# A change to a kernel

A Trainium2 kernel in Tile for eight cores. Each change is traced through the code before it is run; then its result is given, and at the end why.

## The inputs

From the reference program:

~~~python
D_MODEL = 1024
BATCH = 1
SEQ = 1024
DEPTH = 2
HEAD_DIM = 64
A_HEADS = 6
A_NOPE = 64
A_ROPE = 32
A_V = 64
Q_LORA = 768
KV_LORA = 256
ROPE_THETA = 10000.0
B_HEADS = 6
DILATED_PATTERNS = ((128, 1), (512, 4), (2048, 16))
C_HEADS = 4
IDX_HEADS = 8
IDX_DIM = 64
TOPK_MAX = 256
Q_BLOCK = 128
A_WIDTH = A_HEADS * A_V
B_WIDTH = B_HEADS * HEAD_DIM
C_WIDTH = C_HEADS * HEAD_DIM
MIX_WIDTH = A_WIDTH + B_WIDTH + C_WIDTH
N_ALIBI = B_HEADS + C_HEADS
SPLIT_SIZES = (Q_LORA, KV_LORA, A_ROPE,
               B_WIDTH, B_WIDTH, B_WIDTH,
               C_WIDTH, C_WIDTH, C_WIDTH,
               IDX_HEADS * IDX_DIM, IDX_DIM, IDX_HEADS,
               MIX_WIDTH)
IN_WIDTH = sum(SPLIT_SIZES)
SPLIT_POINTS = [int(v) for v in np.cumsum(SPLIT_SIZES)[:-1]]
ALPHA = (2 * DEPTH) ** 0.25
BETA = (8 * DEPTH) ** -0.25
kernel_name = "hybrid_mla_dilated_dsa_deepnorm"
F32 = jnp.float32
_drawn_inputs = setup_float32
def setup_float32(seed: int = 0) -> dict:
    key = jax.random.key(0)
    ks = jax.random.split(key, 14)
    nrm = jax.random.normal
    return {
        "x": nrm(ks[0], (BATCH, SEQ, D_MODEL), F32),
        "c": nrm(ks[1], (BATCH, D_MODEL), F32),
        "w_ada": nrm(ks[2], (DEPTH, D_MODEL, 3 * D_MODEL), F32) * (0.1 * D_MODEL ** -0.5),
        "b_ada": nrm(ks[3], (DEPTH, 3 * D_MODEL), F32) * 0.02,
        "w_in": nrm(ks[4], (DEPTH, D_MODEL, IN_WIDTH), F32) * D_MODEL ** -0.5,
        "q_norm_g": 1.0 + 0.02 * nrm(ks[5], (DEPTH, Q_LORA), F32),
        "kv_norm_g": 1.0 + 0.02 * nrm(ks[6], (DEPTH, KV_LORA), F32),
        "w_uq": nrm(ks[7], (DEPTH, Q_LORA, A_HEADS * (A_NOPE + A_ROPE)), F32) * Q_LORA ** -0.5,
        "w_uk": nrm(ks[8], (DEPTH, KV_LORA, A_HEADS * A_NOPE), F32) * KV_LORA ** -0.5,
        "w_uv": nrm(ks[9], (DEPTH, KV_LORA, A_HEADS * A_V), F32) * KV_LORA ** -0.5,
        "w_out": nrm(ks[10], (DEPTH, MIX_WIDTH, D_MODEL), F32) * (BETA * MIX_WIDTH ** -0.5),
        "ln_g": 1.0 + 0.02 * nrm(ks[11], (DEPTH, D_MODEL), F32),
        "ln_b": 0.02 * nrm(ks[12], (DEPTH, D_MODEL), F32),
    }
def setup_float32(seed=0):
    import zlib
    import numpy as np
    out = dict(_drawn_inputs(seed))
    spreads = {}
    factors = {'b_ada': 6.647, 'q_norm_g': 8.0, 'kv_norm_g': 8.0, 'w_uq': 2.985, 'w_uk': 3.328}
    for name, (base, spread) in spreads.items():
        noise = np.random.default_rng([zlib.crc32(name.encode()), seed]).standard_normal(out[name].shape)
        drawn = base * np.exp(spread * noise) if base else spread * noise
        out[name] = __import__('jax').numpy.asarray(drawn.astype(out[name].dtype))
    for name, factor in factors.items():
        out[name] = (out[name] * factor).astype(out[name].dtype)
    return out
def setup_inputs():
    return {k: jnp.asarray(v).astype(jnp.bfloat16) for k, v in setup_float32(0).items()}
~~~

## The kernel

This version passes the check below. Parts that the changes do not touch are left out, as marked.

~~~python
import math
from contextlib import ExitStack
from concourse.libnrt import PhysicalAddress, get_dma_mask_from_physical, logical_to_physical_core_id
import numpy as np
import ml_dtypes
import concourse.bass as bass
from concourse import mybir
F32 = mybir.dt.float32
F16 = mybir.dt.float16
BF16 = mybir.dt.bfloat16
OP = mybir.AluOpType
ACTF = mybir.ActivationFunctionType
AX = mybir.AxisListType
ALPHA = 4.0 ** 0.25
ASC = 96.0 ** -0.5
SLOPES = [2.0 ** (-8.0 * i / 10) for i in range(1, 11)]
GROUPS = [list(range(8))]
NBIS = 10
# ... lines 19 to 25 left out
def _tables():
    S = 1024
# ... lines 28 to 33 left out
    cm = np.where(dist >= 0, 0.0, -1e30).astype(ml_dtypes.bfloat16).reshape(8, 128, S)
    def btab(d, slope, neg):
        mult = ((d >= 0) & (d <= 128)) * 1.0 + ((d >= 0) & (d <= 512) & (d % 4 == 0)) + ((d >= 0) & (d % 16 == 0))
# ... lines 37 to 44 left out
    fl = np.zeros((8, 128, 8), np.float32)
# ... lines 46 to 55 left out
def kernel(tc, ins, outs):
# ... lines 57 to 61 left out
    t_cm = nc.inline_tensor(cm_np, "t_cm")
# ... lines 63 to 67 left out
    with ExitStack() as st:
        cpool = st.enter_context(tc.sbuf_pool(name="const", bufs=1))
        wpool = st.enter_context(tc.sbuf_pool(name="w", bufs=7))
        w1 = st.enter_context(tc.sbuf_pool(name="w1", bufs=1))
        gp = st.enter_context(tc.sbuf_pool(name="gath", bufs=1))
        ap1 = st.enter_context(tc.sbuf_pool(name="act1", bufs=1))
        ap2 = st.enter_context(tc.sbuf_pool(name="act2", bufs=2))
        sm = st.enter_context(tc.sbuf_pool(name="small", bufs=3))
        s4 = st.enter_context(tc.sbuf_pool(name="small4", bufs=5))
        psS = st.enter_context(tc.psum_pool(name="psS", bufs=2))
        psT = st.enter_context(tc.psum_pool(name="psT", bufs=2))
        psM = st.enter_context(tc.psum_pool(name="psM", bufs=2))
        mm = nc.tensor.matmul
        def S_tile():
            return psS.tile([128, 1024], F32, name="S", tag="S")
        def T_tile(dt=F16, w=1024):
            return psT.tile([128, w], dt, name="T", tag="T")
        def M_tile():
            return psM.tile([128, 512], F32, name="M", tag="M")
        def core_slice(t):
            return t[bass.ds(pid, 1), :, :].rearrange("o p n -> (o p) n")
# ... lines 89 to 103 left out
        CH = {
# ... lines 105 to 108 left out
        ORDER = ["x1", "x0", "ckv", "cq0", "cq1", "kb", "vb", "qb", "kc", "vc", "qc", "g0", "g1", "g2"]
        def after(tile_, src):
            if src is None:
                nc.gpsimd.memset(tile_, 0.0)
            else:
                nc.scalar.copy(tile_, src)
        def load_w(l, d=None, names=ORDER, gates={}):
            d = {} if d is None else d
            for n in names:
                c0, n_ = CH[n]
                w = wpool.tile([128, 8, 384], BF16, name="wc", tag="wc")
                if n in gates:
                    after(w[0:1, 0, 0:1], gates[n])
                nc.sync.dma_start(out=w[:, :, 0:n_], in_=ins["w_in"][l, :, c0:c0 + n_].rearrange("(k p) n -> p k n", p=128))
                d[n] = w
                if n == "x0" and l == 0:
                    cs_ = cpool.tile([128, 32], F32, name="cs")
                    nc.sync.dma_start(out=cs_[:], in_=core_slice(t_cs))
                    d["cs"] = cs_
# ... lines 128 to 140 stand in the diff
            wo = w1.tile([128, 8, 1024], BF16, name="wo", tag="wo")
            after(wo[0:1, 0, 0:1], gate)
# ... lines 143 to 148 stand in the diff
        idb = cpool.tile([128, 128], BF16, name="idb")
        nc.vector.tensor_copy(idb[:], idf[:])
        idh = cpool.tile([128, 128], F16, name="idh")
        nc.vector.tensor_copy(idh[:], idf[:])
        ones = cpool.tile([128, 128], F32, name="ones")
        nc.vector.memset(ones[:], 1.0)
        mhalf = cpool.tile([128, 1], F32, name="mhalf")
# ... lines 156 to 159 left out
        iot = cpool.tile([128, 8], F32, name="iot")
# ... lines 161 to 163 left out
        nc.tensor.transpose(vt[:], vecb[:], idb[0:48, 0:48])
        vec = cpool.tile([128, 48], F32, name="vec")
        nc.vector.tensor_copy(vec[:], vt[:])
        sc_t = cpool.tile([128, 8], F32, name="sc_t")
        nc.scalar.activation(sc_t[:], vec[:, 0:8], ACTF.Tanh, scale=0.5)
        nc.vector.tensor_scalar(sc_t[:], sc_t[:], 0.5, 0.5, OP.mult, OP.add)
        nc.vector.tensor_mul(sc_t[:], sc_t[:], vec[:, 0:8])
# ... lines 171 to 177 stand in the diff
                    mm(pm[:, j, :], wada[l][:, k, j * 128:(j + 1) * 128], sc2[:, k, :], start=(k == 0), stop=(k == 7))
            me = cpool.tile([128, 3], F32, name="mod_me%d" % l)
# ... lines 180 to 189 stand in the diff
            if l == 1:
                t = cpool.tile([128, 8], F32, name="lnmod")
                nc.vector.tensor_mul(t[:], vec[:, 38:46], m[:, 8:16])
# ... lines 193 to 207 stand in the diff
            nc.sync.dma_start(out=nd[:], in_=core_slice(t_nd))
            nc.sync.dma_start(out=fl[:], in_=core_slice(t_fl))
        fl = cpool.tile([128, 8], F32, name="fl")
        tb1 = cpool.tile([128, 1024], F32, name="tb1")
        tb2 = cpool.tile([128, 2560], F16, name="tb2")
        nd = cpool.tile([128, 1024], F16, name="nd")
# ... lines 214 to 219 left out
        mK1 = gp.tile([128, 8, 2, 128], F16, name="mK1", tag="mK1")
        mQ1 = gp.tile([128, 8, 2, 128], F16, name="mQ1", tag="mQ1")
        krp = ap1.tile([128, 1, 96], F16, name="krp", tag="krp")
# ... lines 223 to 228 left out
        for l in range(2):
            full_lo = l == 0
            mc = modc[l]
            hf = ap2.tile([128, 8, 128], F32, name="hf", tag="Sm")
            hh = ap1.tile([128, 8, 128], F16, name="hh", tag="hh")
            hl = ap1.tile([128, 8, 128], BF16, name="hl", tag="hl")
# ... lines 235 to 246 left out
            for k in range(2):
                ks = slice(k * 4, k * 4 + 4)
                (nc.vector if k == 0 else nc.gpsimd).tensor_tensor(hl[:, ks, :], hf[:, ks, :], hh[:, ks, :], OP.subtract)
            def gt_(shape, name, dt=F16):
                return gp.tile(shape, dt, name=name, tag=name)
            mi = gt_([128, 128], "mi")
# ... lines 253 to 264 stand in the diff
                    mm(o, h[:, k, :], w[:, k, c0:c0 + n], start=(i == 0), stop=(i == len(steps) - 1))
            def col_proj(o, wf, lo=False):
                steps = [(hh, k) for k in range(8)] + ([(hl, k) for k in range(8)] if lo else [])
                for i, (h, k) in enumerate(steps):
                    mm(o, wf(k), h[:, k, :], start=(i == 0), stop=(i == len(steps) - 1))
            def rope(dst, src, nh, eng=nc.vector):
                t1 = ap1.tile([128, 6, 32], F32, name="rp1", tag="rp1")
# ... lines 272 to 281 left out
            def v3(t):
                return t[:].rearrange("p (a b) -> p a b", b=128)
            up = W["up"]
            sh = ap1.tile([128, 3, 128], F16, name="sh", tag="sh")
            sl = ap1.tile([128, 3, 128], F16, name="sl", tag="sl")
            def stg(ps_, scale, eng=nc.vector):
                nc.scalar.mul(sh[:], ps_[:, 0:3, :], scale)
                if eng is nc.gpsimd:
                    sf = ap1.tile([128, 3, 128], F32, name="sf", tag="th")
                    nc.scalar.mul(sf[:], ps_[:, 0:3, :], scale)
                    nc.gpsimd.tensor_tensor(sl[:], sf[:], sh[:], OP.subtract)
# ... lines 293 to 302 stand in the diff
            def send_a2a(i, g, m):
                if len(g.shape) == 4:
                    ga, ma = g[:].rearrange("p r a b -> p r (a b)"), m[:].rearrange("p r a b -> p r (a b)")
                else:
                    ga, ma = g[:], m[:]
                cc.remote_dma_broadcast_einops(ga, ma, remote_sem=cc.sems[i], rearrange="R p S f -> S p R f")
                cc.wait_inc(cc.sems[i], 16, acquire=[g[:]])
            w = W["x1"]
            pk = M_tile()
            col_proj(pk[0:64, 0:128], lambda k: w[:, k, 256:320], lo=full_lo)
# ... lines 313 to 318 stand in the diff
            nc.vector.tensor_copy(wi[:], pw[:, 0:8])
            qiT = ap1.tile([128, 4, 128], F16, name="qiT", tag="qiT")
            pk = M_tile()
            for t in range(4):
                ww = W["x0"] if t < 2 else W["x1"]
                col_proj(v3(pk)[:, t, :], lambda k: ww[:, k, (t % 2) * 128:(t % 2) * 128 + 128], lo=full_lo)
            nc.scalar.copy(qiT[:], v3(pk))
# ... lines 326 to 362 stand in the diff
                for c_ in (ck_h, ck_l):
                    for k in range(2):
                        mm(pkn[:, t, :], up[:, 6 + k, t * 128:(t + 1) * 128], c_[:, k, :], start=(i == 0), stop=(i == 3))
                        i += 1
            stg(pkn, 1.0)
            nc.gpsimd.tensor_copy(mK1[0:64, 0:6:2, 0, :], sh[0:64, :, :])
            nc.vector.tensor_copy(mK1[0:64, 1:6:2, 0, :], sh[64:128, :, :])
            nc.gpsimd.tensor_copy(mK1[0:64, 0:6:2, 1, :], sh[0:64, :, :])
            nc.vector.tensor_copy(mK1[0:64, 1:6:2, 1, :], sh[64:128, :, :])
            nc.vector.tensor_copy(mK1[64:128, 0:6:2, 0, :], sl[0:64, :, :])
            nc.gpsimd.tensor_copy(mK1[64:128, 1:6:2, 0, :], sl[64:128, :, :])
            pv = M_tile()
            i = 0
            for c_ in (ck_h, ck_l):
                for k in range(2):
# ... lines 378 to 409 stand in the diff
            thr = sm.tile([128, 1], F32, name="thr", tag="thr")
            nc.vector.tensor_max(mx[:], mx2[:, 0:1], mx2[:, 1:2])
            nc.vector.tensor_tensor(mn[:], mn2[:, 0:1], mn2[:, 1:2], OP.min)
            nc.vector.tensor_sub(rng[:], mx[:], mn[:])
            nc.vector.tensor_scalar(rng[:], rng[:], 1.001, 1e-30, OP.mult, OP.add)
            nc.vector.scalar_tensor_tensor(mn[:], rng[:], -0.0005, mn[:], OP.mult, OP.add)
            stp = sm.tile([128, NBIS + 1], F32, name="stp", tag="stp")
            for k in range(NBIS + 1):
                nc.gpsimd.tensor_scalar(stp[:, k:k + 1], rng[:], 2.0 ** -(k + 1), 0.0, OP.mult, OP.add)
# ... lines 419 to 424 stand in the diff
            for i in range(2):
                p_ = M_tile()
                row_proj(p_[:, 0:384], W["cq%d" % i], 0, 384, lo=True)
                nc.scalar.activation(junk[:, 0:384], p_[:, 0:384], ACTF.Square, accum_out=ss2[:, i:i + 1])
                nc.scalar.copy(cqs[:, i * 384:(i + 1) * 384], p_[:, 0:384])
            ssq = sm.tile([128, 1], F32, name="ssq", tag="ssq")
            nc.gpsimd.tensor_tensor(ssq[:], ss2[:, 0:1], ss2[:, 1:2], OP.add)
            rq = rstd_of(ssq[:], 768, 1e-6, "q", nc.gpsimd)
            nc.vector.scalar_tensor_tensor(cqs[:], cqs[:], rq[:], gq[:], OP.mult, OP.mult)
            def put_b(name, m1, j, scale):
                pk = M_tile()
# ... lines 436 to 446 left out
            pv = M_tile()
# ... lines 448 to 458 left out
            nc.scalar.copy(cq_h[:], ptf[:, 0:6, :])
            nc.vector.tensor_sub(cq_l[:], ptf[:, 0:6, :], cq_h[:])
            put_b("qb", mQ1, 1, -0.125)
            pr_ = M_tile()
            for k in range(6):
                mm(pr_[:, 0:192].rearrange("p (h b) -> p h b", b=32), cq_h[:, k, :], up[:, k, :].rearrange("p (h b) -> p h b", b=96)[:, :, 64:96], start=(k == 0), stop=(k == 5))
# ... lines 465 to 470 stand in the diff
                for c_ in (cq_h, cq_l):
                    for k in range(6):
                        mm(pqn[:, t, :], upn[:, k, t * 128:(t + 1) * 128], c_[:, k, :], start=(i == 0), stop=(i == 11))
                        i += 1
            pt = T_tile()
            for h in range(6):
                nc.tensor.transpose(pt[0:96, h * 128:(h + 1) * 128], qrp[:, h, :], idh[:])
            nc.scalar.copy(mQ1[64:96, 0:6, 1, :], v3(pt)[64:96, 0:6, :])
            stg(pqn, -ASC, nc.gpsimd)
            nc.gpsimd.tensor_copy(mQ1[0:64, 0:6:2, 0, :], sh[0:64, :, :])
            nc.scalar.copy(mQ1[0:64, 1:6:2, 0, :], sh[64:128, :, :])
            nc.scalar.copy(mQ1[64:128, 0:6:2, 0, :], sh[0:64, :, :])
            nc.gpsimd.tensor_copy(mQ1[64:128, 1:6:2, 0, :], sh[64:128, :, :])
            nc.gpsimd.tensor_copy(mQ1[0:64, 0:6:2, 1, :], sl[0:64, :, :])
# ... lines 485 to 497 stand in the diff
                load_w(0, W, ORDER[12:], {"g1": None})
            load_w_late(l, W, None)
            qcT = ap1.tile([128, 2, 128], F16, name="qcT", tag="qcT")
            pk = M_tile()
# ... lines 502 to 507 stand in the diff
                wada.append(wada1)
                nc.sync.dma_start(out=wada1[:], in_=ins["w_ada"][1].rearrange("(k p) n -> p k n", p=128))
                Wn = load_w(1)
            cnt = sm.tile([128, NBIS], F32, name="cnt", tag="cnt")
            dd = sm.tile([128, 1], F32, name="dd", tag="dd")
            junk8 = ap1.tile([128, 1024], BF16, name="junk8", tag="junk8")
            for k in range(NBIS):
# ... lines 515 to 556 stand in the diff
            yT = ap1.tile([128, 8, 128], F16, name="yT", tag="yT")
            so = [None]
            wo16 = W["wo"][:].bitcast(F16)
            def mk1(b):
                def scores(o, r0, r1):
# ... lines 562 to 568 stand in the diff
                off = sum((2 * v + 2) * 128 for v in range(u))
# ... lines 570 to 577 stand in the diff
                def scores(o, r0, r1):
                    mm(o, qcT[b0:b0 + 64, h // 2, :], gcv[b0:b0 + 64, r0:r1, (h // 2) * 128:(h // 2) * 128 + 128], start=True, stop=False)
# ... lines 580 to 586 stand in the diff
            ctx = [{} for _ in range(N)]
            def st_s(i):
                nb, scores, mask, vfn, store = units[i]
                S = ctx[i]["S"] = S_tile()
                for r0 in range(0, nb, 4):
                    r1 = min(nb, r0 + 4)
                    scores(v3(S)[:, r0:r1, :], r0, r1)
            def st_max(i):
                nb, scores, mask, vfn, store = units[i]
                wd = nb * 128
                Sm = ctx[i]["Sm"] = ap2.tile([128, 1024], F32, name="Sm", tag="Sm")
                mx_ = ctx[i]["mx"] = sm.tile([128, 1], F32, name="mxh", tag="mxh")
                nc.vector.tensor_tensor_reduce(Sm[:, 0:wd], ctx[i]["S"][:, 0:wd], mask(), 1.0, 3e38, OP.add, OP.min, mx_[:])
            def st_exp(i):
                wd = units[i][0] * 128
                P = ctx[i]["P"] = ap2.tile([128, 1024], F16, name="P", tag="P")
                rs = ctx[i]["rs"] = s4.tile([128, 1], F32, name="rs", tag="rs")
                nc.scalar.activation(P[:, 0:wd], ctx[i]["Sm"][:, 0:wd], ACTF.Exp, bias=ctx[i]["mx"][:], scale=-1.0, accum_out=rs[:])
            def st_t(i):
                pt = ctx[i]["pt"] = T_tile()
                for r in range(units[i][0]):
                    nc.tensor.transpose(pt[:, r * 128:(r + 1) * 128], ctx[i]["P"][:, r * 128:(r + 1) * 128], idh[:])
            def st_ev(i, eng):
                wd = units[i][0] * 128
                PT = ctx[i]["PT"] = ap2.tile([128, 1024], F16, name="PT", tag="Pt")
                if eng is nc.scalar:
                    nc.scalar.copy(PT[:, 0:wd], ctx[i]["pt"][:, 0:wd])
                else:
                    nc.vector.tensor_copy(PT[:, 0:wd], ctx[i]["pt"][:, 0:wd])
            def st_o(i):
                nb, scores, mask, vfn, store = units[i]
                o = ctx[i]["o"] = M_tile()
# ... lines 619 to 627 stand in the diff
                    nc.tensor.transpose(pt[:, k * 128:(k + 1) * 128], y[:, k * 128:(k + 1) * 128], idh[:])
                nc.scalar.copy(yT[:, k0:k1, :], v3(pt)[:, k0:k1, :])
                if so[0] is None:
                    so[0] = S_tile()
                for half in range(2):
# ... lines 633 to 638 stand in the diff
            cco_cm = tc.collective(replica_groups=GROUPS, shared_outs=[or1[:], or2[:]], sems=2)
            cc = cco_cm.__enter__()
            kqv = KQ[:].rearrange("p (u b) a f -> p u b a f", b=2)
            for u in range(4):
                nc.gpsimd.tensor_scalar(qsel[:, u, :], kqv[:, u, 0, 1, :], fl[0:64, 2 * u:2 * u + 1], 1.0, OP.mult, OP.mult)
                nc.gpsimd.tensor_scalar(qa[:, u, :], kqv[:, u, 1, 1, :], fl[0:64, 2 * u + 1:2 * u + 2], 1.0, OP.mult, OP.mult)
            nc.gpsimd.tensor_tensor(qsel[:], qsel[:], qa[:], OP.add)
            st_s(0)
            for i in range(N + 3):
# ... lines 648 to 651 left out
                if 0 <= i - 3 < N:
                    if i - 3 == N - 1:
                        orv = or2[:].rearrange("p (a b) f -> p a b f", b=2)
                        nc.gpsimd.tensor_tensor(o2[:], orv[:, :, 0, :], orv[:, :, 1, :], OP.add)
                        nc.gpsimd.tensor_tensor(yv[:, 8:12, :], o2[:], gv[:, 8:12, :], OP.mult)
                        y_out(0, 6)
                    st_o(i - 3)
                if i < N:
                    st_max(i)
                if 0 <= i - 2 < N:
                    st_ev(i - 2, nc.vector if i % 2 else nc.scalar)
                if i < N:
# ... lines 664 to 673 stand in the diff
                    send_a2a(1, or2, os2)
                    cco_cm.__exit__(None, None, None)
                    nc.gpsimd.tensor_tensor(yv[:, 0:8, :], or1[:], gv[:, 0:8, :], OP.mult)
# ... lines 677 to 683 stand in the diff
            for half in range(2):
                hs = slice(half * 512, half * 512 + 512)
                nc.vector.scalar_tensor_tensor(z[:, hs], so[0][:, hs], 1.0, ax[:, hs], OP.mult, OP.add, accum_out=sz[:, half:half + 1])
                nc.scalar.activation(zj[:, hs], z[:, hs], ACTF.Square, accum_out=sz[:, 2 + half:3 + half])
            mean = sm.tile([128, 1], F32, name="mean", tag="mean")
            var = sm.tile([128, 1], F32, name="var", tag="var")
# ... lines 690 to 695 left out
            if l == 0:
                for half in range(2):
                    hs = slice(half * 512, half * 512 + 512)
                    nc.vector.tensor_scalar(z[:, hs], z[:, hs], mean[:], rl_[:], OP.subtract, OP.mult)
                xsrc = z
                ln0 = (W["lng"], W["lnb"])
                W = Wn
            else:
                xo = ap1.tile([128, 1024], BF16, name="xo", tag="junk8")
                for half in range(2):
                    hs = slice(half * 512, half * 512 + 512)
                    nc.vector.scalar_tensor_tensor(z[:, hs], z[:, hs], mean[:], W["lng"][:, hs], OP.subtract, OP.mult)
                for half in range(2):
                    hs = slice(half * 512, half * 512 + 512)
                    nc.vector.scalar_tensor_tensor(xo[:, hs], z[:, hs], rl_[:], W["lnb"][:, hs], OP.mult, OP.add)
                ev = w1.tile([128, 8, 1024], BF16, name="ev", tag="wo")
                with tc.collective(replica_groups=GROUPS, shared_outs=[ev[:]], sems=2) as cc:
                    for arm in tc.SwitchCoreId([mybir.EngineType.Pool]):
# ... lines 714 to 717 left out
                        for half in range(2):
                            hs = slice(half * 512, half * 512 + 512)
                            cc.remote_dma(ev[:, rank, hs], xo[:, hs], remote_sem=cc.sems[half], pid=pa.pnc, routing_id=pa.rid, dma_engine_mask=mask)
                        if rank == 0:
                            total = sum(bin(get_dma_mask_from_physical(logical_to_physical_core_id(arm.logical + r, arm.node_id_4), dst)).count("1") for r in range(8))
                            for half in range(2):
                                cc.wait_inc(cc.sems[half], total, acquire=[ev[:, :, half * 512:half * 512 + 512]])
                with tc.If(pid == 0):
                    for half in range(2):
                        hs = slice(half * 512, half * 512 + 512)
                        nc.sync.dma_start(out=out[0, :, hs].rearrange("(r p) f -> p r f", p=128), in_=ev[:, :, hs])
~~~

## The check

Each version is built for the chip and then run in the instruction-level simulator with its race detector on. The run must end, and the outputs must be finite and agree with the reference within bounds. A version can fail by a data race, a semaphore race, a deadlock, NaN or inf, wrong values, a read of memory that it has not written, or a refusal by the build. The simulator fills memory that was never written with NaN and refuses most reads of bytes that still belong to an earlier tile. Tile gives a tile its slot at its first write; tiles of one tag take their slots in the order in which the code first writes them, while other ready work may be reordered; a deadlock over slots is found when the kernel is built. The race detector takes semaphore waits and drains, with what follows from them, as order. Queue order serves between TensorE's matmuls and transposes, except in the row-tile case below; on another engine it does not order a compute instruction's write after an earlier compute instruction's read, whatever the distance. It also counts as data races, when nothing orders them, two engines on one PSUM bank and 32-partition quadrant, reads included; two matmuls from different row tiles of one tiling mode into one bank and quadrant; and two Pool instructions in which different Q7 cores both read or both write the same 16 partitions, the cores being counted from each operand's start partition. A wait on an engine's compute instruction covers its earlier compute instructions. Most reads of SBUF or PSUM bytes last written under another tensor's name are refused, padding included.

## Change 1, to the kernel above

~~~diff
--- before.py
+++ after.py
@@ -128,13 +128,14 @@
                 if n == "ckv":
                     up = d["up"] = w1.tile([128, 10, 576], BF16, name="wup", tag="wup")
                     if "up" in gates:
-                        after(up[0:1, 0, 0:1], gates["up"])
                         after(up[0:1, 6, 0:1], gates["up"])
                         after(up[0:1, 8, 0:1], gates["up"])
                     nc.sync.dma_start(out=up[:, 6:8, 0:384], in_=ins["w_uk"][l].rearrange("(k p) n -> p k n", p=128))
                     nc.sync.dma_start(out=up[:, 8:10, 0:384], in_=ins["w_uv"][l].rearrange("(k p) n -> p k n", p=128))
                 if n == "cq1":
                     up = d["up"]
+                    if n in gates:
+                        after(up[0:1, 0, 0:1], None)
                     nc.sync.dma_start(out=up[:, 0:6, :], in_=ins["w_uq"][l].rearrange("(k p) n -> p k n", p=128))
             return d
         def load_w_late(l, d, gate):
@@ -143,6 +144,7 @@
             nc.sync.dma_start(out=wo[:], in_=ins["w_out"][l].rearrange("(k p) n -> p k n", p=128))
             lng = w1.tile([128, 1024], BF16, name="lng", tag="lng")
             lnb = w1.tile([128, 1024], BF16, name="lnb", tag="lnb")
+            after(lnb[0:1, 0:1], None)
             nc.sync.dma_start(out=lng[:], in_=ins["ln_g"][l:l + 1, :].to_broadcast([128, 1024]))
             nc.sync.dma_start(out=lnb[:], in_=ins["ln_b"][l:l + 1, :].to_broadcast([128, 1024]))
             d.update(wo=wo, lng=lng, lnb=lnb)
@@ -171,7 +173,13 @@
         sc2 = cpool.tile([128, 8, 2], F16, name="sc2")
         nc.vector.tensor_copy(sc2[:, :, 0], sc_t[:])
         nc.vector.tensor_sub(sc2[:, :, 1], sc_t[:], sc2[:, :, 0])
-        def calc_mod(l):
+        def open_exchange(l):
+            gi, gcv, K1, Q1, KQ, V = [gp.tile(sh_, F16, name=n_, tag=n_) for n_, sh_ in (
+                ("gi", [128, 8, 128]), ("gcv", [128, 8, 512]), ("K1", [128, 8, 2, 128]), ("Q1", [128, 8, 2, 128]), ("KQ", [64, 8, 2, 128]), ("V", [128, 8, 128]))]
+            ma = cpool.tile([128, 8, 3], F32, name="mod_all%d" % l)
+            cm = tc.collective(replica_groups=GROUPS, shared_outs=[gi[:], gcv[:], K1[:], Q1[:], KQ[:], V[:], ma[:]], sems=7)
+            return cm, cm.__enter__(), ma, (gi, gcv, K1, Q1, KQ, V)
+        def calc_mod(l, cc, ma):
             pm = psM.tile([128, 3, 2], F32, name="pm", tag="M")
             for j in range(3):
                 for k in range(8):
@@ -180,10 +188,8 @@
             mt = cpool.tile([128, 3], F32, name="mod_t%d" % l)
             nc.vector.tensor_add(mt[:], pm[:, :, 0], vec[:, 8 + 3 * l:11 + 3 * l])
             nc.vector.tensor_add(me[:], mt[:], pm[:, :, 1])
-            ma = cpool.tile([128, 8, 3], F32, name="mod_all%d" % l)
-            with tc.collective(replica_groups=GROUPS, shared_outs=[ma[:]], sems=1) as cc:
-                cc.remote_dma_broadcast_einops(ma[:], me[:], remote_sem=cc.sems[0], repeat="R p f -> S p R f")
-                cc.wait_inc(cc.sems[0], 16, acquire=[ma[:]])
+            cc.remote_dma_broadcast_einops(ma[:], me[:], remote_sem=cc.sems[6], repeat="R p f -> S p R f")
+            cc.wait_inc(cc.sems[6], 16, acquire=[ma[:]])
             m = cpool.tile([128, 24], F32, name="modc%d" % l)
             nc.vector.tensor_copy(m[:], ma[:].rearrange("p r j -> p (r j)"))
             nc.vector.tensor_scalar(m[:, 8:24], m[:, 8:24], 1.0, None, OP.add)
@@ -193,15 +199,17 @@
                 nc.vector.tensor_add(m[:, 0:8], m[:, 0:8], t[:])
                 nc.vector.tensor_mul(m[:, 8:16], m[:, 8:16], vec[:, 30:38])
             return m, me
-        mod0, me0 = calc_mod(0)
+        exch = [open_exchange(0), None]
+        mod0, me0 = calc_mod(0, exch[0][1], exch[0][2])
         modc = [mod0, None]
         ax = ap1.tile([128, 1024], F32, name="ax", tag="ax")
         nc.gpsimd.tensor_scalar(ax[:], xb[:], ALPHA, 0.0, OP.mult, OP.add)
         xsrc = xb
-        W = load_w(0, None, ORDER[:7], {"x0": me0[0:1, 0:1], "up": me0[0:1, 1:2]})
+        W = load_w(0, None, ORDER[:4], {"x0": me0[0:1, 0:1], "up": me0[0:1, 1:2], "ckv": me0[0:1, 2:3], "cq0": me0[0:1, 1:2]})
         cmA = cpool.tile([128, 1024], BF16, name="cmA")
-        nc.sync.dma_start(out=cmA[:], in_=core_slice(t_cm))
         def load_tables(gate):
+            after(cmA[0:1, 0:1], gate)
+            nc.sync.dma_start(out=cmA[:], in_=core_slice(t_cm))
             after(tb1[0:1, 0:1], gate)
             nc.sync.dma_start(out=tb1[:], in_=core_slice(t_t1))
             nc.sync.dma_start(out=tb2[:], in_=core_slice(t_t2))
@@ -253,12 +261,7 @@
             mcv = gt_([128, 512], "mcv")
             mKQ = gt_([64, 8, 2, 128], "mKQ")
             mV = gt_([128, 8, 128], "mV")
-            gi = gt_([128, 8, 128], "gi")
-            gcv = gt_([128, 8, 512], "gcv")
-            K1 = gt_([128, 8, 2, 128], "K1")
-            Q1 = gt_([128, 8, 2, 128], "Q1")
-            KQ = gt_([64, 8, 2, 128], "KQ")
-            V = gt_([128, 8, 128], "V")
+            cc_cm, cc, _, (gi, gcv, K1, Q1, KQ, V) = exch[l]
             def row_proj(o, w, c0, n, lo=False):
                 steps = [(hh, k) for k in range(8)] + ([(hl, k) for k in range(8)] if lo else [])
                 for i, (h, k) in enumerate(steps):
@@ -293,10 +296,8 @@
                     return
                 nc.vector.scalar_tensor_tensor(sl[:], ps_[:, 0:3, :], scale, sh[:], OP.mult, OP.subtract)
             cst = cst if l else W["cs"]
-            ms = tc.manual_schedule(engines={mybir.EngineType.Pool})
+            ms = tc.manual_schedule(engines={mybir.EngineType.Pool, mybir.EngineType.PE})
             ms.__enter__()
-            cc_cm = tc.collective(replica_groups=GROUPS, shared_outs=[gi[:], gcv[:], K1[:], Q1[:], KQ[:], V[:]], sems=6)
-            cc = cc_cm.__enter__()
             def send_all(i, g, m):
                 cc.remote_dma_broadcast_einops(g[:], m[:], remote_sem=cc.sems[i], repeat="R p f -> S p R f")
                 cc.wait_inc(cc.sems[i], 16, acquire=[g[:]])
@@ -313,6 +314,10 @@
             nc.scalar.copy(mi[0:64, :], pk[0:64, 0:128])
             nc.vector.tensor_copy(mi[64:128, :], pk[0:64, 0:128])
             send_all(0, gi, mi)
+            if l == 0:
+                load_w(0, W, ORDER[4:7], {"cq1": None, "kb": None, "vb": None})
+                load_tables(None)
+                load_w(0, W, ORDER[7:12])
             pw = M_tile()
             row_proj(pw[:, 0:8], w, 320, 8, lo=full_lo)
             wi = sm.tile([128, 8], F32, name="wi", tag="wi")
@@ -326,37 +331,59 @@
             dg = ap1.tile([128, 8, 128], F16, name="dg", tag="dg")
             for h in range(8):
                 nc.gpsimd.tensor_scalar(dg[:, h, :], idh[:], wi[:, h:h + 1], 1.0, OP.mult, OP.mult)
-            if l == 0:
-                load_tables(None)
-                load_w(0, W, ORDER[7:12])
-            if l == 1:
-                ax = ap1.tile([128, 1024], F32, name="ax", tag="ax")
-                nc.gpsimd.tensor_tensor(ax[:], xsrc[:], ln0[0][:], OP.mult)
-                nc.gpsimd.tensor_tensor(ax[:], ax[:], ln0[1][:], OP.add)
-                nc.gpsimd.tensor_scalar(ax[:], ax[:], ALPHA, 0.0, OP.mult, OP.add)
             w = W["ckv"]
             pc = M_tile()
             row_proj(pc[:, 0:288], w, 0, 288, lo=True)
             rope(krp, pc[:, 256:288].unsqueeze(1), 1)
-            pt = T_tile()
-            nc.tensor.transpose(pt[0:96, 0:128], krp[:, 0, :], idh[:])
-            nc.scalar.copy(mK1[64:96, 0:6, 1, :], pt[64:96, 0:128].unsqueeze(1).to_broadcast([32, 6, 128]))
             junk = ap2.tile([128, 1024], F16, name="junk", tag="Pt")
             ss = sm.tile([128, 1], F32, name="ss", tag="ss")
             nc.scalar.activation(junk[:, 0:256], pc[:, 0:256], ACTF.Square, accum_out=ss[:])
             rk = rstd_of(ss[:], 256, 1e-6, "k")
             ckn = ap2.tile([128, 768], F32, name="ckn", tag="Sm")
             nc.vector.tensor_scalar(ckn[:, 0:256], pc[:, 0:256], rk[:], None, OP.mult)
+            score = ap1.tile([128, 1024], F32, name="score", tag="score")
+            mx2 = sm.tile([128, 2], F32, name="mx2", tag="mx2")
+            mn2 = sm.tile([128, 2], F32, name="mn2", tag="mn2")
+            rls, pss = {}, {}
+            def sc_l(n):
+                half, pr = n // 4, n % 4
+                L = S_tile()
+                for j in range(2):
+                    mm(v3(L)[:, j * 4:(j + 1) * 4, :], qiT[j * 64:(j + 1) * 64, pr, :], gi[j * 64:(j + 1) * 64, half * 4:half * 4 + 4, :], start=True, stop=True)
+                rl = rls[n] = ap2.tile([128, 1024], F16, name="rl", tag="P")
+                if n % 3 == 2:
+                    nc.vector.tensor_scalar(rl[:], L[:], 0.0, None, OP.max)
+                else:
+                    nc.scalar.activation(rl[:], L[:], ACTF.Relu)
+            def sc_acc(n):
+                half, pr = n // 4, n % 4
+                if pr == 0:
+                    pss[half] = psT.tile([128, 512], F32, name="ps", tag="T")
+                ps = pss[half]
+                for j in range(2):
+                    mm(ps[:], dg[:, pr * 2 + j, :], rls[n][:, j * 512:(j + 1) * 512], start=(pr == 0 and j == 0), stop=(pr == 3 and j == 1))
+                if pr == 3:
+                    hs = slice(half * 512, half * 512 + 512)
+                    nc.vector.tensor_reduce(mn2[:, half:half + 1], ps[:], AX.X, OP.min)
+                    nc.vector.tensor_tensor_reduce(score[:, hs], ps[:], cmA[:, hs], 1.0, -1e30, OP.add, OP.max, mx2[:, half:half + 1])
+            sc_l(0)
+            sc_l(1)
+            pt = T_tile()
+            nc.tensor.transpose(pt[0:96, 0:128], krp[:, 0, :], idh[:])
+            nc.scalar.copy(mK1[64:96, 0:6, 1, :], pt[64:96, 0:128].unsqueeze(1).to_broadcast([32, 6, 128]))
             ptf = psT.tile([128, 2, 128], F32, name="ptf", tag="T")
             for k in range(2):
                 nc.tensor.transpose(ptf[:, k, :], ckn[:, k * 128:(k + 1) * 128], idf[:])
-            ck_f = ap2.tile([128, 6, 128], F32, name="ck_f", tag="Sm")
+            ck_f = ap1.tile([128, 2, 128], F32, name="ck_f", tag="th")
             ck_h = ap1.tile([128, 2, 128], F16, name="ck_h", tag="ckh")
             ck_l = ap1.tile([128, 2, 128], BF16, name="ck_l", tag="ckl")
             for k in range(2):
                 nc.vector.tensor_scalar(ck_f[:, k, :], ptf[:, k, :], vec[:, 26 + 2 * l + k:27 + 2 * l + k], None, OP.mult)
-            nc.vector.tensor_copy(ck_h[:], ck_f[:, 0:2, :])
-            nc.vector.tensor_sub(ck_l[:], ck_f[:, 0:2, :], ck_h[:])
+            nc.vector.tensor_copy(ck_h[:], ck_f[:])
+            nc.vector.tensor_sub(ck_l[:], ck_f[:], ck_h[:])
+            sc_acc(0)
+            sc_l(2)
+            sc_acc(1)
             pkn = psS.tile([128, 8, 128], F32, name="pkn", tag="S")
             for t in range(3):
                 i = 0
@@ -378,32 +405,20 @@
                     mm(pv[:, 0:384], c_[:, k, :], up[:, 8 + k, 0:384], start=(i == 0), stop=(i == 3))
                     i += 1
             nc.scalar.copy(mV[:, 0:6, 0:64], pv[:, 0:384].rearrange("p (a b) -> p a b", b=64))
+            for n in range(3, 8):
+                sc_l(n)
+                sc_acc(n - 1)
+            sc_acc(7)
             upn = w1.tile([128, 6, 384], BF16, name="upn", tag="upn")
             nc.gpsimd.tensor_copy(upn[:].rearrange("p k (h b) -> p k h b", b=64), up[:, 0:6, :].rearrange("p k (h b) -> p k h b", b=96)[:, :, :, 0:64])
             gb = ap1.tile([128, 1024], F32, name="gb", tag="gb")
-            for q in range(2):
+            def gate_row(q):
                 pg = M_tile()
                 for t in range(4):
                     dgf = ap2.tile([128, 128], F32, name="dgf", tag="dgf")
                     nc.gpsimd.tensor_scalar(dgf[:], idf[:], mc[:, 16 + q * 4 + t:17 + q * 4 + t], 1.0, OP.mult, OP.mult)
                     mm(pg[:, t * 128:(t + 1) * 128], ones[:], dgf[:], start=True, stop=True)
                 nc.scalar.copy(gb[:, q * 512:(q + 1) * 512], pg[:])
-            score = ap1.tile([128, 1024], F32, name="score", tag="score")
-            mx2 = sm.tile([128, 2], F32, name="mx2", tag="mx2")
-            mn2 = sm.tile([128, 2], F32, name="mn2", tag="mn2")
-            for half in range(2):
-                ps = psT.tile([128, 512], F32, name="ps", tag="T")
-                for pr in range(4):
-                    L = S_tile()
-                    for j in range(2):
-                        mm(v3(L)[:, j * 4:(j + 1) * 4, :], qiT[j * 64:(j + 1) * 64, pr, :], gi[j * 64:(j + 1) * 64, half * 4:half * 4 + 4, :], start=True, stop=True)
-                    rl = ap2.tile([128, 1024], F16, name="rl", tag="P")
-                    nc.scalar.activation(rl[:], L[:], ACTF.Relu)
-                    for j in range(2):
-                        mm(ps[:], dg[:, pr * 2 + j, :], rl[:, j * 512:(j + 1) * 512], start=(pr == 0 and j == 0), stop=(pr == 3 and j == 1))
-                hs = slice(half * 512, half * 512 + 512)
-                nc.vector.tensor_reduce(mn2[:, half:half + 1], ps[:], AX.X, OP.min)
-                nc.vector.tensor_tensor_reduce(score[:, hs], ps[:], cmA[:, hs], 1.0, -1e30, OP.add, OP.max, mx2[:, half:half + 1])
             mx = sm.tile([128, 1], F32, name="mx", tag="mx")
             mn = sm.tile([128, 1], F32, name="mn", tag="mn")
             rng = sm.tile([128, 1], F32, name="rng", tag="rng")
@@ -419,6 +434,7 @@
             nc.vector.scalar_tensor_tensor(thr[:], rng[:], 0.5, mn[:], OP.mult, OP.add)
             cqs = ap2.tile([128, 768], F32, name="cqs", tag="Sm")
             gq = w1.tile([128, 768], BF16, name="gq", tag="lng")
+            after(gq[0:1, 0:1], None)
             nc.sync.dma_start(out=gq[:], in_=ins["q_norm_g"][l:l + 1, :].to_broadcast([128, 768]))
             ss2 = sm.tile([128, 2], F32, name="ss2", tag="ss2")
             junk = ap2.tile([128, 1024], F16, name="junk", tag="Pt")
@@ -465,6 +481,13 @@
             prs = ap1.tile([128, 6, 32], F32, name="prs", tag="prs")
             nc.scalar.mul(prs[:], pr_[:, 0:192].rearrange("p (h b) -> p h b", b=32), -ASC)
             rope(qrp, prs, 6, nc.gpsimd)
+            pk = M_tile()
+            for t in range(2):
+                col_proj(v3(pk)[:, t, :], lambda k: W["kc"][:, k, t * 128:(t + 1) * 128])
+            nc.scalar.copy(mcv[:, 0:256], pk[:, 0:256])
+            pv = M_tile()
+            row_proj(pv[:, 0:256], W["vc"], 0, 256)
+            nc.scalar.copy(mcv[:, 256:512], pv[:, 0:256])
             pqn = psS.tile([128, 8, 128], F32, name="pqn", tag="S")
             for t in range(3):
                 i = 0
@@ -485,13 +508,6 @@
             nc.scalar.copy(mQ1[0:64, 1:6:2, 1, :], sl[64:128, :, :])
             send_a2a(3, Q1, mQ1)
             send_a2a(4, KQ, mKQ)
-            pk = M_tile()
-            for t in range(2):
-                col_proj(v3(pk)[:, t, :], lambda k: W["kc"][:, k, t * 128:(t + 1) * 128])
-            nc.scalar.copy(mcv[:, 0:256], pk[:, 0:256])
-            pv = M_tile()
-            row_proj(pv[:, 0:256], W["vc"], 0, 256)
-            nc.scalar.copy(mcv[:, 256:512], pv[:, 0:256])
             send_all(5, gcv, mcv)
             cc_cm.__exit__(None, None, None)
             if l == 0:
@@ -502,6 +518,35 @@
             for t in range(2):
                 col_proj(v3(pk)[:, t, :], lambda k: W["qc"][:, k, t * 128:(t + 1) * 128])
             nc.scalar.mul(qcT[:], v3(pk)[:, 0:2, :], -0.125)
+            gt = ap1.tile([128, 1024], F32, name="gt", tag="gt")
+            g_ps = {}
+            def gate(i, part=0, parts=1):
+                g0, gn = [(0, 384), (384, 384), (768, 256)][i]
+                if part == 0:
+                    g_ps[i] = M_tile()
+                p_ = g_ps[i]
+                steps = [(hh, k) for k in range(8)] + ([(hl, k) for k in range(8)] if full_lo else [])
+                n = len(steps) // parts
+                for j in range(part * n, part * n + n):
+                    h, k = steps[j]
+                    mm(p_[:, 0:gn], h[:, k, :], W["g%d" % i][:, k, 0:gn], start=(j == 0), stop=(j == len(steps) - 1))
+                if part < parts - 1:
+                    return
+                th = ap1.tile([128, 384], F32, name="th", tag="th")
+                hs = slice(g0, g0 + gn)
+                nc.scalar.activation(th[:, 0:gn], p_[:, 0:gn], ACTF.Tanh, scale=0.5)
+                nc.scalar.copy(gt[:, hs], p_[:, 0:gn])
+                nc.gpsimd.tensor_scalar(th[:, 0:gn], th[:, 0:gn], 0.5, 0.5, OP.mult, OP.add)
+                nc.gpsimd.tensor_tensor(gt[:, hs], th[:, 0:gn], gt[:, hs], OP.mult)
+            gate_row(0)
+            gate_row(1)
+            for i in range(1 if l == 0 else 3):
+                gate(i)
+            if l == 1:
+                ax = ap1.tile([128, 1024], F32, name="ax", tag="ax")
+                nc.gpsimd.tensor_tensor(ax[:], xsrc[:], ln0[0][:], OP.mult)
+                nc.gpsimd.tensor_tensor(ax[:], ax[:], ln0[1][:], OP.add)
+                nc.gpsimd.tensor_scalar(ax[:], ax[:], ALPHA, 0.0, OP.mult, OP.add)
             ms.__exit__(None, None, None)
             if l == 0:
                 wada1 = wpool.tile([128, 8, 384], BF16, name="wada1", tag="wc")
@@ -515,42 +560,10 @@
                 nc.vector.tensor_scalar(junk8[:], score[:], thr[:], None, OP.is_ge, OP.add, accum_out=cnt[:, k:k + 1])
                 nc.vector.scalar_tensor_tensor(dd[:], cnt[:, k:k + 1], 255.5, stp[:, k:k + 1], OP.is_ge, OP.mult)
                 nc.vector.scalar_tensor_tensor(thr[:], dd[:], stp[:, k + 1:k + 2] if k < NBIS - 1 else stp[:, k:k + 1], thr[:], OP.subtract, OP.add)
-            hi = sm.tile([128, 1], F32, name="hi", tag="hi")
-            nc.vector.tensor_add(hi[:], thr[:], stp[:, NBIS - 1:NBIS])
-            cl = sm.tile([128, NBIS], F32, name="cl", tag="cl")
-            chi = sm.tile([128, 1], F32, name="chi", tag="chi")
-            nc.vector.scalar_tensor_tensor(cl[:], cnt[:], 255.5, cnt[:], OP.is_lt, OP.mult)
-            nc.vector.tensor_reduce(chi[:], cl[:], AX.X, OP.max)
-            sw = ap2.tile([128, 1024], F32, name="sw", tag="Sm")
-            nc.vector.tensor_scalar(sw[:], score[:], hi[:], -1e30, OP.is_ge, OP.mult)
-            nc.vector.tensor_add(sw[:], sw[:], score[:])
-            m8 = sm.tile([128, 8], F32, name="m8", tag="m8")
-            nc.vector.max(m8[:], sw[:])
-            nc.vector.tensor_scalar(chi[:], chi[:], -1.0, 255.0, OP.mult, OP.add)
-            oh = sm.tile([128, 8], F32, name="oh", tag="oh")
-            nc.vector.tensor_scalar(m8[:], m8[:], thr[:], None, OP.subtract)
-            nc.vector.scalar_tensor_tensor(oh[:], iot[:], chi[:], m8[:], OP.is_equal, OP.mult)
-            nc.vector.tensor_reduce(dd[:], oh[:], AX.X, OP.max)
-            nc.vector.tensor_scalar(dd[:], dd[:], 0.0, None, OP.max)
-            dl = sm.tile([128, 1], F32, name="dl", tag="dl")
-            nc.vector.scalar_tensor_tensor(dl[:], dd[:], 1.0 - 2.0 ** -20, thr[:], OP.mult, OP.add)
-            selm = ap1.tile([128, 1024], F16, name="selm", tag="junk8")
-            nc.vector.tensor_scalar(selm[:], score[:], dl[:], 30000.0, OP.is_lt, OP.mult)
             os1, or1, os2, or2 = [gp.tile([128, 8, 64], F32, name=n, tag=n) for n in ("os1", "or1", "os2", "or2")]
             qsel = ap1.tile([64, 4, 128], F16, name="qsel", tag="qsel")
             qa = ap1.tile([64, 4, 128], F16, name="qa", tag="qa")
             y = ap1.tile([128, 1024], F16, name="y", tag="y")
-            gt = ap1.tile([128, 1024], F32, name="gt", tag="gt")
-            def gate(i):
-                g0, gn = [(0, 384), (384, 384), (768, 256)][i]
-                th = ap1.tile([128, 384], F32, name="th", tag="th")
-                p_ = M_tile()
-                row_proj(p_[:, 0:gn], W["g%d" % i], 0, gn, lo=full_lo)
-                hs = slice(g0, g0 + gn)
-                nc.scalar.activation(th[:, 0:gn], p_[:, 0:gn], ACTF.Tanh, scale=0.5)
-                nc.scalar.copy(gt[:, hs], p_[:, 0:gn])
-                nc.gpsimd.tensor_scalar(th[:, 0:gn], th[:, 0:gn], 0.5, 0.5, OP.mult, OP.add)
-                nc.gpsimd.tensor_tensor(gt[:, hs], th[:, 0:gn], gt[:, hs], OP.mult)
             gv = gt[:].rearrange("p (a b) -> p a b", b=64)
             yv = y[:].rearrange("p (a b) -> p a b", b=64)
             o2 = ap1.tile([128, 4, 64], F32, name="o2", tag="o2")
@@ -562,7 +575,7 @@
                     mm(o, Q1[:, b, 0, :], K1[:, r0:r1, 0, :], start=True, stop=False)
                     mm(o, Q1[0:96, b, 1, :], K1[0:96, r0:r1, 1, :], start=False, stop=True)
                 def store(o, ri):
-                    nc.vector.tensor_scalar(os1[:, b, :], o, ri, None, OP.mult)
+                    nc.vector.tensor_scalar(os1[:, b, :], o, ri, None, OP.divide)
                 return b + 1, scores, lambda: tb1[:, (7 - b) * 128:1024], lambda r: V[:, r, 0:64], store
             def mk2(u):
                 nb = 2 * u + 2
@@ -570,8 +583,7 @@
                 def scores(o, r0, r1):
                     mm(o, qsel[:, u, :], KQ[:, r0:r1, 0, :], start=True, stop=True)
                 def store(o, ri):
-                    for j in range(2):
-                        nc.vector.tensor_scalar(os2[:, 2 * u + j, :], o, ri, fl[:, 2 * u + j:2 * u + j + 1], OP.mult, OP.mult)
+                    nc.vector.scalar_tensor_tensor(os2[:, 2 * u:2 * u + 2, :], o.unsqueeze(1).to_broadcast([128, 2, 64]), ri, fl[:, 2 * u:2 * u + 2].unsqueeze(2).to_broadcast([128, 2, 64]), OP.divide, OP.mult)
                 return nb, scores, lambda: tb2[:, off:off + nb * 128], lambda r: V[:, r, 64:128], store
             def mk3(h):
                 b0 = (h % 2) * 64
@@ -580,7 +592,7 @@
                     mm(o, dsl[:, h, :], nd[:, r0 * 128:r1 * 128].rearrange("p (a b) -> p a b", b=128), start=False, stop=True)
                 def store(o, ri):
                     hs = slice(768 + h * 64, 832 + h * 64)
-                    nc.vector.scalar_tensor_tensor(y[:, hs], o, ri, gt[:, hs], OP.mult, OP.mult)
+                    nc.vector.scalar_tensor_tensor(y[:, hs], o, ri, gt[:, hs], OP.divide, OP.mult)
                 return 8, scores, lambda: selm[:], lambda r: gcv[:, r, 256 + h * 64:320 + h * 64], store
             units = [mk1(b) for b in range(8)] + [mk2(u) for u in range(4)] + [mk3(h) for h in range(4)]
             N = len(units)
@@ -619,9 +631,7 @@
                 for r in range(nb):
                     mm(o[:, 0:64], ctx[i]["PT"][:, r * 128:(r + 1) * 128], vfn(r), start=(r == 0), stop=(r == nb - 1))
             def st_out(i):
-                ri = s4.tile([128, 1], F32, name="ri", tag="ri")
-                nc.vector.reciprocal(ri[:], ctx[i]["rs"][:])
-                units[i][4](ctx[i]["o"][:, 0:64], ri[:])
+                units[i][4](ctx[i]["o"][:, 0:64], ctx[i]["rs"][:])
             def y_out(k0, k1):
                 pt = T_tile()
                 for k in range(k0, k1):
@@ -633,6 +643,29 @@
                     hs = slice(half * 512, half * 512 + 512)
                     for k in range(k0, k1):
                         mm(so[0][:, hs], yT[:, k, :], wo16[:, k, hs], start=(k == 0), stop=(k == 7))
+            def finish_search():
+                hi = sm.tile([128, 1], F32, name="hi", tag="hi")
+                nc.vector.tensor_add(hi[:], thr[:], stp[:, NBIS - 1:NBIS])
+                cl = sm.tile([128, NBIS], F32, name="cl", tag="cl")
+                chi = sm.tile([128, 1], F32, name="chi", tag="chi")
+                nc.vector.scalar_tensor_tensor(cl[:], cnt[:], 255.5, cnt[:], OP.is_lt, OP.mult)
+                nc.vector.tensor_reduce(chi[:], cl[:], AX.X, OP.max)
+                sw = ap2.tile([128, 1024], F32, name="sw", tag="Sm")
+                nc.vector.tensor_scalar(sw[:], score[:], hi[:], -1e30, OP.is_ge, OP.mult)
+                nc.vector.tensor_add(sw[:], sw[:], score[:])
+                m8 = sm.tile([128, 8], F32, name="m8", tag="m8")
+                nc.vector.max(m8[:], sw[:])
+                nc.vector.tensor_scalar(chi[:], chi[:], -1.0, 255.0, OP.mult, OP.add)
+                oh = sm.tile([128, 8], F32, name="oh", tag="oh")
+                nc.vector.tensor_scalar(m8[:], m8[:], thr[:], None, OP.subtract)
+                nc.vector.scalar_tensor_tensor(oh[:], iot[:], chi[:], m8[:], OP.is_equal, OP.mult)
+                nc.vector.tensor_reduce(dd[:], oh[:], AX.X, OP.max)
+                nc.vector.tensor_scalar(dd[:], dd[:], 0.0, None, OP.max)
+                dl = sm.tile([128, 1], F32, name="dl", tag="dl")
+                nc.vector.scalar_tensor_tensor(dl[:], dd[:], 1.0 - 2.0 ** -20, thr[:], OP.mult, OP.add)
+                selm = ap1.tile([128, 1024], F16, name="selm", tag="junk8")
+                nc.vector.tensor_scalar(selm[:], score[:], dl[:], 30000.0, OP.is_lt, OP.mult)
+                return selm
             ET = mybir.EngineType
             ms = tc.manual_schedule(engines={ET.Pool, ET.PE, ET.DVE, ET.Activation})
             ms.__enter__()
@@ -664,10 +697,12 @@
                     st_exp(i)
                 if 0 <= i - 3 < N:
                     st_out(i - 3)
+                if i == 5:
+                    selm = finish_search()
                 if 3 <= i < 11:
                     nc.gpsimd.tensor_tensor(wo16[:, i - 3, :], W["wo"][:, i - 3, :], gb[:], OP.mult)
-                if i in (2, 5, 8):
-                    gate((i - 2) // 3)
+                if l == 0 and 3 <= i < 7:
+                    gate((i - 3) // 2 + 1, (i - 3) % 2, 2)
                 if i - 3 == 7:
                     send_a2a(0, or1, os1)
                 if i - 3 == 11:
@@ -677,7 +712,8 @@
             y_out(6, 8)
             ms.__exit__(None, None, None)
             if l == 0:
-                modc[1] = calc_mod(1)[0]
+                exch[1] = open_exchange(1)
+                modc[1] = calc_mod(1, exch[1][1], exch[1][2])[0]
             z = ap2.tile([128, 1024], F32, name="z", tag="Sm")
             zj = ap2.tile([128, 1024], F16, name="zj", tag="P")
             sz = sm.tile([128, 4], F32, name="sz", tag="sz")
~~~

### Trace

1. The hunks, in order.
- `load_w`: the `up[0:1, 0, 0:1]` marker moves to the `cq1` branch.
- `load_w_late`: a Pool memset on `lnb` (w1, tag `lnb`, 1 buffer).
- `open_exchange` and `calc_mod`: one collective with 7 semaphores, also carrying `ma`.
- The preamble loads only `ORDER[:4]`; `cmA` moves into `load_tables`.
- The gather tiles come from `exch[l]`.
- PE joins the manual schedule; the collective opening leaves it.
- `ORDER[4:7]`, the tables and `ORDER[7:12]` are loaded after send 0.
- `ax` for `l == 1` leaves the place before `ckv`; the index score is split into `sc_l` and `sc_acc`; `ck_f` takes tag `th`.
- `gate_row` becomes a function.
- `gq` (w1, tag `lng`) gets a Pool memset.
- The `kc`/`vc` projections move up.
- `gate` (in layer 0 only `gate(0)`), `gate_row` and the `ax` block of `l == 1` go to the end of the first manual schedule.
- The search tail becomes `finish_search`, called at `i == 5`.
- The stores divide by `rs`.
- `calc_mod(1)` opens the second exchange.

2. Do the weight slots go round in layer 0? Tag `wc` has 7 buffers. x1, x0, ckv, cq0 take four; cq1, kb, vb take the other three, so their Pool memsets find free slots. Then qb follows x0, kc follows x1, vc follows ckv, qc follows cq0 and g0 follows cq1. PE in program order uses x1 and x0 for `mi`, `pw` and `qiT`, then ckv, cq0 and cq1. Each holder's last use stands before the newcomer's first use on PE. g1's memset waits for kb, which the query section has finished with by then. wada1 and the layer 1 pieces are DMAs written after that. No cycle in this tag.

3. Does each partial DMA of `up` stay ordered? In layer 0 the memsets on rows 6 and 8 precede the `w_uk` and `w_uv` DMAs, and the memset on row 0 precedes the `w_uq` DMA on the same tile. Each one-element mark is overwritten by its DMA before the PE reads it. Closed by the overlapping write.

4. Can PE in program order stick in the score section? `rl` has tag `P` with 2 buffers: `sc_l(0)` and `sc_l(1)` fill both, `sc_acc(0)` stands before `sc_l(2)`, and `sc_acc(1)` before `sc_l(3)`. From there the loop writes `sc_l(n)`, then `sc_acc(n - 1)`: at n = 3 the slot of rl 1 is free since `sc_acc(1)`; at n = 7 the slot of rl 5 is free since `sc_acc(5)`. PSUM tag `T` has 2 slots: `pt` and `ptf` are evacuated by the time ps for half 0 needs a slot, and half 1 begins at `sc_acc(4)`, after `sc_acc(3)` has ended half 0. Tag `S`: each `L` is drained by ScalarE or VectorE. No cycle here either.

5. Do the two row tiles of `sc_l` collide? j = 0 uses rows 0 to 63 and writes columns 0 to 511 of `L`; j = 1 uses rows 64 to 127 and columns 512 to 1023. At 512 fp32 that is one 2 KiB bank each, so the two row tiles write different banks, which the Trainium skill's PSUM page requires. Closed.

6. Are the new operands legal on their engine? `os2[:, 2 * u:2 * u + 2, :]` is [128, 2, 64]; `o.unsqueeze(1).to_broadcast([128, 2, 64])` is one PSUM input and the `fl` broadcast is one SBUF input, with `rs` as a [P, 1] scalar. One tensor input from PSUM keeps to the VectorE limit on that page. `rs` has 5 buffers and is read three trips after `st_exp`: 4 live, which fits. The division replaces reciprocal and multiply.

7. Is `selm` ready for the lambda in `mk3`? It is assigned at `i == 5`; unit 12 first calls the mask in `st_max(12)`. The name exists by then. `sw` at `i == 5` takes tag `Sm` after `st_exp(5)`, which reads Sm 5. Closed.

8. Who uses tag `lng` of `w1`, which has `bufs=1`? By first write: `gq` of layer 0, `lng` of layer 0, `gq` of layer 1, `lng` of layer 1. At the end of layer 0, `ln0 = (W["lng"], W["lnb"])` keeps the layer 0 `lng`. Its readers include, in layer 1, `nc.gpsimd.tensor_tensor(ax[:], xsrc[:], ln0[0][:], OP.mult)`.

9. Does that read still come before `gq` of layer 1? Before the change the `ax` block stood ahead of `w = W["ckv"]`, so ahead of `gq`. Now it stands after `gate(i)`, shortly before `ms.__exit__`, and so after `after(gq[0:1, 0:1], None)`. That call, with `src` None, is `nc.gpsimd.memset(tile_, 0.0)`: a Pool instruction and the first write of `gq`.

10. Can the scheduler run the `ax` multiply first? The section is under `tc.manual_schedule(engines={mybir.EngineType.Pool, mybir.EngineType.PE})`, so Pool keeps the written order. The memset on `gq` needs the only `lng` slot. That slot is released once every accessor of the layer 0 tile is done, and one accessor is the `ax` multiply, later on the same Pool queue. The memset waits for the multiply and the multiply stands behind the memset: a cycle, on every schedule.

11. Is there a second place? `load_w_late(1, W, None)` now does `after(lnb[0:1, 0:1], None)`, a Pool memset on the single `lnb` slot. The layer 0 `lnb` is read by `nc.gpsimd.tensor_tensor(ax[:], ax[:], ln0[1][:], OP.add)`, again later on Pool. The `lng` DMA in the same function has the same dependency. In layer 0 no earlier `lng` or `lnb` tile is read late, so the trouble starts in layer 1.

12. Could an unseen line lift the cycle? `xsrc` and `ln0` are set in printed lines, and the `ax` read of both tiles is printed; hidden lines can only add readers. The buffers are 1 by `w1 = st.enter_context(tc.sbuf_pool(name="w1", bufs=1))`.

13. Weighing: the weight slots, score section and `selm` close. The `lng` slot cycle is certain and is found while slots are assigned, before anything runs, so no race or wrong value can come first. The forecast is a deadlock over slots at the build, first at `gq` in layer 1.

Verdict before the run: it deadlocks (chance of passing: 4 in 100).

### Result

The version deadlocked.

~~~text
concourse.bass_interp.DeadlockException: Deadlock detected!
Tile gq_1888 (needed by I-1889, InstMemset from kernel.py::112) is waiting for a slot of tag 'lng' of pool 'w1' (bufs=1); all of that tag's slots are held by lng_860.
If the tiles on a line above must be live at the same time, raise bufs= for their tag or give some of them another tag.
Core 0, ins I-1890, InstDMACopy from kernel.py::438 deadlocked waiting for instruction I-1889, InstMemset from kernel.py::112 to complete in instruction I-1890
Core 0, ins I-1932, InstTensorTensor from kernel.py::447 deadlocked waiting for instruction I-1889, InstMemset from kernel.py::112 to start in instruction I-1932
Core 0, ins I-1934, InstTensorScalarPtr from kernel.py::224 deadlocked waiting for instruction I-1932, InstTensorTensor from kernel.py::447 to complete in instruction I-1934
Core 0, ins I-1936, InstTensorTensor from kernel.py::226 deadlocked waiting for instruction I-1934, InstTensorScalarPtr from kernel.py::224 to complete in instruction I-1936
Core 0, ins I-1937, InstTensorScalarPtr from kernel.py::449 deadlocked waiting for instruction I-1889, InstMemset from kernel.py::112 to complete in instruction I-1937
Core 0, ins I-1937, InstTensorScalarPtr from kernel.py::449 deadlocked waiting for instruction I-1890, InstDMACopy from kernel.py::438 to complete in instruction I-1937
Core 0, ins I-1937, InstTensorScalarPtr from kernel.py::449 deadlocked waiting for instruction I-1936, InstTensorTensor from kernel.py::226 to complete in instruction I-1937
Core 0, ins I-1965, InstTensorCopy from kernel.py::456 deadlocked waiting for instruction I-1936, InstTensorTensor from kernel.py::226 to start in instruction I-1965
Core 0, ins I-1967, InstTensorCopy from kernel.py::460 deadlocked waiting for instruction I-1965, InstTensorCopy from kernel.py::456 to start in instruction I-1967
Core 0, ins I-1969, InstTensorCopy from kernels/tile_own_3b29a
~~~

## Why change 1 failed

Another version passed the same check. Against the failing version (the hunks that bear on the fault; 6 others are left out):

~~~diff
--- before.py
+++ after.py
@@ -409,6 +409,11 @@
                 sc_l(n)
                 sc_acc(n - 1)
             sc_acc(7)
+            if l == 1:
+                ax = ap1.tile([128, 1024], F32, name="ax", tag="ax")
+                nc.gpsimd.tensor_tensor(ax[:], xsrc[:], ln0[0][:], OP.mult)
+                nc.gpsimd.tensor_tensor(ax[:], ax[:], ln0[1][:], OP.add)
+                nc.gpsimd.tensor_scalar(ax[:], ax[:], ALPHA, 0.0, OP.mult, OP.add)
             upn = w1.tile([128, 6, 384], BF16, name="upn", tag="upn")
             nc.gpsimd.tensor_copy(upn[:].rearrange("p k (h b) -> p k h b", b=64), up[:, 0:6, :].rearrange("p k (h b) -> p k h b", b=96)[:, :, :, 0:64])
             gb = ap1.tile([128, 1024], F32, name="gb", tag="gb")
@@ -542,11 +547,6 @@
             gate_row(1)
             for i in range(1 if l == 0 else 3):
                 gate(i)
-            if l == 1:
-                ax = ap1.tile([128, 1024], F32, name="ax", tag="ax")
-                nc.gpsimd.tensor_tensor(ax[:], xsrc[:], ln0[0][:], OP.mult)
-                nc.gpsimd.tensor_tensor(ax[:], ax[:], ln0[1][:], OP.add)
-                nc.gpsimd.tensor_scalar(ax[:], ax[:], ALPHA, 0.0, OP.mult, OP.add)
             ms.__exit__(None, None, None)
             if l == 0:
                 wada1 = wpool.tile([128, 8, 384], BF16, name="wada1", tag="wc")
~~~

The `lng` tag of `w1` has one slot (`bufs=1`). After layer 0 it is held by the layer 0 `lng`, kept through `ln0 = (W["lng"], W["lnb"])`; its late reader is `nc.gpsimd.tensor_tensor(ax[:], xsrc[:], ln0[0][:], OP.mult)` in layer 1. The change moved that reader behind `after(gq[0:1, 0:1], None)`, a Pool memset and the first write of the layer 1 `gq`. `manual_schedule` keeps Pool in written order there, so the memset (I-1889) waits for the slot of lng_860 while the slot's last reader stands behind it on Pool. The message names gq_1888, lng_860 and the memset. The rule comes from the check's statement, slot at first write, and from the message.

In the passing kernel the `ax` block stood before `w = W["ckv"]`, ahead of `gq`, whose first write was then the DMA.

Hunks 1 and 2 put the `ax` block after `sc_acc(7)`, ahead of `gq`, and remove the later copy. This cures the cycle: the reader now precedes the memset. The 6 other hunks are not printed here.

On a chip. The build stops while the instructions are being ordered, so no program exists and nothing reaches a chip.

The trace in hindsight. The forecast was right. Steps 8 to 10 decided it: one `lng` slot, the moved reader, Pool in written order. Those three steps hold. Step 3 is wrong in a detail: the `up` gate is `me0[0:1, 1:2]`, not None, so `after` puts ScalarE copies, not memsets, on rows 6 and 8; the order it claims still stands. Step 1's last line is wrong too: `open_exchange(1)` opens the second exchange, and `calc_mod(1, ...)` then uses it. In step 11 the layer 1 `lng` DMA takes its slot from the layer 1 `gq`, as step 8 lists, so it depends on the late read only through `gq`. Step 11's memset on `lnb` had the same dependency on the late `ln0[1]` read; no printed hunk removes that memset, and hunk 1 reads `ln0[1]` ahead of it, so that cycle is gone too. The result settles that the `gq` memset is met first. Step 6's divisions were not tested by this run, since the build stopped; the printed hunks of the other version do not touch them. Step 12 rested on printed lines.

To carry over. When a block that reads a tile kept from the previous layer is moved later on an engine in manual order, check whether a new tile of the same single-buffer tag is first written earlier on that engine.
